# A change to a kernel

A Trainium2 kernel in Tile. Each change is traced through the code before it is run; then its result is given, and at the end why.

## The inputs

From the reference program:

~~~python
D_MODEL = 2048
BATCH = 1
SEQ = 256
DEPTH = 1
PLE_DIM = 256
MIX_W = D_MODEL
HGRN_W = MIX_W // 2
CONV_W = MIX_W - HGRN_W
HGRN_HEAD_DIM = 128
HGRN_HEADS = HGRN_W // HGRN_HEAD_DIM
HGRN_CHUNK = 64
CONV_K = 3
CONV_GROUPS = 8
D_FF = 5632
EPS = 1e-6
MIX_IN = 4 * HGRN_W + 3 * CONV_W
SPLITS = [HGRN_W, 2 * HGRN_W, 3 * HGRN_W, 4 * HGRN_W,
          4 * HGRN_W + CONV_W, 4 * HGRN_W + 2 * CONV_W]
kernel_name = "hymba_hgrn2_shortconv_macaron"
_first_inputs = setup_inputs
_narrow_inputs = setup_inputs
~~~

The reference program's inputs, by name, type and shape:

~~~text
x: float32 [1, 256, 2048]
p: float32 [1, 1, 256, 256]
norm_ffn1: float32 [1, 2048]
ffn1_gate: float32 [1, 2048, 5632]
ffn1_up: float32 [1, 2048, 5632]
ffn1_down: float32 [1, 5632, 2048]
norm_mix: float32 [1, 2048]
w_in: float32 [1, 2048, 7168]
conv_w: float32 [1, 3, 1024]
hgrn_lb_logits: float32 [2, 1024]
hgrn_norm: float32 [1, 128]
conv_norm: float32 [1, 1024]
w_out: float32 [1, 2048, 2048]
norm_ffn2: float32 [1, 2048]
ffn2_gate: float32 [1, 2048, 5632]
ffn2_up: float32 [1, 2048, 5632]
ffn2_down: float32 [1, 5632, 2048]
norm_ple: float32 [1, 2048]
w_ple: float32 [1, 256, 2048]
w_ple_gate: float32 [1, 2048, 2048]
norm_final: float32 [2048]
~~~

## The kernel

This version passes the check below.

~~~python
from contextlib import ExitStack
import concourse.bass as bass
import concourse.tile as tile
from concourse import mybir
from concourse._compat import with_exitstack
F32 = mybir.dt.float32
F32R = mybir.dt.float32r
I32 = mybir.dt.int32
AF = mybir.ActivationFunctionType
ALU = mybir.AluOpType
PSUM = bass.MemoryType.PSUM
P = 128
T = 256
T2 = 2 * T
NB = 16
NF = 44
NH = 8
EPS = 1e-6
MAGIC = float(0x5F3759DF)
STAGES = (2, 8, 32)
HW = 2 * NH
NM = 64 + 192 * len(STAGES)
C_FFN1, C_MIX, C_FFN2, C_PLE, C_FIN = 0, 16, 32, 48, 64
C_HN, C_CN, C_CW, C_LB, C_SEL, C_ID = 80, 81, 89, 113, 129, 139
NCST = C_ID + P
RAW_BUFS = 3
LOAD_AHEAD = 3
SPLIT_AHEAD = 2
class Step:
    def __init__(self, src, nk, mm, epi=None):
        self.src, self.nk, self.mm, self.epi = src, nk, mm, epi
        self.hooks = []
        self.before = self.after = None
@with_exitstack
def kernel_body(
    ctx: ExitStack, tc: tile.TileContext,
    xT, pT, cst_d, masks_d, w_first, w1g, w1u, w1d, w_in, w_i, w_out, w2g, w2u, w2d, w_pe, w_pg, out,
):
    nc = tc.nc
    V, A, TE = nc.vector, nc.scalar, nc.tensor
    const = ctx.enter_context(tc.tile_pool(name="const", bufs=1))
    wpool = ctx.enter_context(tc.tile_pool(name="wpool", bufs=4))
    tmp = ctx.enter_context(tc.tile_pool(name="tmp", bufs=2))
    psum = ctx.enter_context(tc.tile_pool(name="psum", bufs=8, space=PSUM))
    hT = const.tile([P, NB, T], F32, name="hT")
    xs = const.tile([P, NB, T2], F32R, name="xs")
    cst = const.tile([P, NCST], F32, name="cst")
    ones = const.tile([P, P], F32, name="ones")
    ones_r = const.tile([P, P], F32R, name="ones_r")
    sel = const.tile([P, 2 * P], F32R, name="sel")
    acc = const.tile([P, T], F32, name="acc")
    rb = const.tile([P, T], F32, name="rb")
    rt = const.tile([P, 2], F32, name="rt")
    lb = const.tile([P, NH], F32, name="lb")
    oml = const.tile([P, NH], F32, name="oml")
    ident = cst[:, C_ID:C_ID + P]
    def tt(shape=(P, T), dtype=F32, tag="t", bufs=6):
        return tmp.tile(list(shape), dtype, tag=tag, name=tag, bufs=bufs)
    def new_raw(s):
        s.raw = wpool.tile([P, NB, P], F32, tag="raw", name="raw", bufs=RAW_BUFS)
    def new_parts(s):
        s.half = s.nk // 2
        s.parts = [tuple(wpool.tile([P, NB // 2, P], F32R, tag=t, name=t) for t in ("hi", "lo"))
                   for _ in range(2)]
    def load_piece(s, a, b):
        nc.sync.dma_start(s.raw[:, a:b, :], s.src[:, a:b, :])
    def split_piece(s, a, b):
        hi, lo = s.parts[a // s.half]
        r, sl = s.raw[:, a:b, :], slice(a % s.half, a % s.half + b - a)
        A.activation(hi[:, sl, :], r, AF.Copy)
        V.tensor_tensor(lo[:, sl, :], r, hi[:, sl, :].bitcast(F32), ALU.subtract)
    def load(s, n=1):
        new_raw(s)
        for i in range(n):
            load_piece(s, i * s.nk // n, (i + 1) * s.nk // n)
    def split(s):
        new_parts(s)
        for k0 in (0, s.half):
            split_piece(s, k0, k0 + s.half)
    def product(hi, lo, m, ps, first, last):
        if not first:
            TE.matmul(ps[:, T:], lo, m[:, :T], start=False, stop=False)
        TE.matmul(ps, hi, m, start=first, stop=last)
        if first:
            TE.matmul(ps[:, T:], lo, m[:, :T], start=False, stop=False)
    def product_one(hi, lo, m, ps, first, last):
        TE.matmul(ps[:, :T], lo, m[:, :T], start=first, stop=False)
        TE.matmul(ps[:, :T], hi, m[:, T:], start=False, stop=False)
        TE.matmul(ps[:, :T], hi, m[:, :T], start=False, stop=last)
    def weights(s, k):
        hi, lo = s.parts[k // s.half]
        return hi[:, k % s.half, :], lo[:, k % s.half, :]
    def products(s, ps, rhs, start=True, stop=True, ks=None, one=False):
        ks = range(s.nk) if ks is None else ks
        f = product_one if one else product
        for i, k in enumerate(ks):
            f(*weights(s, k), rhs(k), ps, start and i == 0, stop and i == len(ks) - 1)
    def new_ps():
        return psum.tile([P, T2], F32, tag="ps", name="ps")
    def halves(ps):
        t = tt()
        A.activation(t, ps[:, T:], AF.Copy)
        V.tensor_tensor(t, ps[:, :T], t, ALU.add)
        return t
    def scaled(ps, dst=None):
        t = halves(ps)
        dst = t if dst is None else dst
        V.tensor_tensor(dst, t, rb, ALU.mult)
        return dst
    def sig(src):
        s = tt(tag="s", bufs=3)
        A.activation(s, src, AF.Sigmoid)
        return s
    def two(dst, src):
        A.activation(dst[:, :T], src, AF.Copy)
        V.tensor_tensor(dst[:, T:], src, dst[:, :T].bitcast(F32), ALU.subtract)
    def two_scaled(dst, src, col):
        A.activation(dst[:, :T], src, AF.Copy, scale=col)
        V.scalar_tensor_tensor(dst[:, T:], src, col, dst[:, :T].bitcast(F32), ALU.mult, ALU.subtract)
    def rsqrt(dst, v):
        V.tensor_scalar(dst.bitcast(I32), v.bitcast(I32), -0.5, MAGIC, ALU.mult, ALU.add)
        for _ in range(3):
            t = tt(shape=dst.shape)
            V.scalar_tensor_tensor(t, v, -0.5, dst, ALU.mult, ALU.mult)
            V.tensor_tensor(t, t, dst, ALU.mult)
            V.scalar_tensor_tensor(dst, t, 1.5, dst, ALU.add, ALU.mult)
    def square_sum(j):
        if j == 0:
            A.activation(acc, hT[:, 0, :], AF.Square)
        else:
            t = tt()
            A.activation(t, hT[:, j, :], AF.Square)
            V.tensor_tensor(acc, acc, t, ALU.add)
    def prep(j, c_gain):
        two_scaled(xs[:, j, :], hT[:, j, :], cst[:, c_gain + j:c_gain + j + 1])
    def row_scale():
        ps = new_ps()
        TE.matmul(ps[:, :T], ones, acc, start=True, stop=True)
        v = tt()
        V.tensor_scalar(v, ps[:, :T], 1.0 / (NB * P), EPS, ALU.mult, ALU.add)
        rsqrt(rb, v)
    def token_sum(ps, src, i, first, last):
        TE.matmul(ps[i][:, 0:1], src[:, i * P:(i + 1) * P], ones[:, 0:1], start=first, stop=last)
    def token_scale(ps):
        v = tt(shape=(P, 2), tag="v2", bufs=1)
        for i in range(2):
            V.tensor_scalar(v[:, i:i + 1], ps[i][:, 0:1], 1.0 / (NB * P), EPS, ALU.mult, ALU.add)
        rsqrt(rt, v)
    def residual(ps, j, c, c_gain, one=False):
        if one:
            V.scalar_tensor_tensor(hT[:, j, :], ps[:, :T], c, hT[:, j, :], ALU.mult, ALU.add)
            prep(j, c_gain)
            square_sum(j)
            return
        t = tt()
        A.activation(t, ps[:, T:], AF.Copy, scale=c)
        V.tensor_tensor(t, hT[:, j, :], t, ALU.add)
        V.scalar_tensor_tensor(hT[:, j, :], ps[:, :T], c, t, ALU.mult, ALU.add)
        prep(j, c_gain)
        square_sum(j)
    steps = []
    def at(i, f):
        steps[i].hooks.append(f)
    def add(*a, **k):
        steps.append(Step(*a, **k))
        return len(steps) - 1
    st = {}
    def gemm_in(epi, one=False):
        def mm(s):
            s.ps = new_ps()
            products(s, s.ps, lambda k: xs[:, k, :], one=one)
        return mm, (lambda s: epi(s.ps))
    def ffn(wg, wu, wd, c_next):
        def g_epi(ps):
            g = scaled(ps)
            s = sig(g)
            V.tensor_tensor(g, g, s, ALU.mult)
            st["g"] = g
        def u_epi(f):
            def epi(ps):
                u = scaled(ps)
                V.tensor_tensor(u, u, st["g"], ALU.mult)
                two(st["hid"][:, f, :], u)
            return epi
        i0 = len(steps)
        for f in range(NF):
            add(wg[f], NB, *gemm_in(g_epi))
            add(wu[f], NB, *gemm_in(u_epi(f)))
        def open_hid(s):
            st["pool"] = ExitStack()
            pool = st["pool"].enter_context(tc.tile_pool(name="hidp", bufs=1))
            st["hid"] = pool.tile([P, NF, T2], F32R, name="hid")
        def close_hid(s):
            st["pool"].close()
        steps[i0].before = open_hid
        for j in range(NB):
            for ci, (k0, n) in enumerate(((0, 16), (16, 16), (32, 12))):
                def mm(s, ci=ci, k0=k0, j=j):
                    if ci == 0:
                        st["d"] = new_ps()
                    products(s, st["d"], lambda k: st["hid"][:, k0 + k, :], start=ci == 0, stop=ci == 2,
                             one=j == NB - 1)
                epi = (lambda s, j=j: residual(st["d"], j, 0.5, c_next, j == NB - 1)) if ci == 2 else None
                add(wd[j][:, k0:k0 + n, :], n, mm, epi)
        steps[-1].after = close_hid
        return i0
    def mixer():
        i0 = len(steps)
        m = {}
        def open_mix(s):
            st["pool"] = ExitStack()
            m1 = st["pool"].enter_context(tc.tile_pool(name="mix1", bufs=1))
            m["Y"] = m1.tile([P, NH, T], F32, name="Y")
            m["Q"] = m1.tile([P, NH, T], F32, name="Q")
            m["masks"] = m1.tile([P, NM], F32, name="masks")
            m["m1"] = m1
            m["ub"] = [m1.tile([P, T + 2], F32, name=f"ub{i}") for i in range(2)]
            nc.sync.dma_start(m["masks"], masks_d)
            for u in m["ub"]:
                nc.gpsimd.memset(u[:, 0:2], 0.0)
            st["hg"] = ExitStack()
            m2 = st["hg"].enter_context(tc.tile_pool(name="mix2", bufs=1))
            m["K"] = m2.tile([P, NH, T], F32, name="K")
            m["f"] = m2.tile([P, NH * T], F32, name="f")
            m["t12"] = m2.tile([P, NH * T // 8], F32, name="t12")
            m["tot"] = [m2.tile([P, NH * T // n], F32, name=f"tot{n}") for n in (*STAGES, P)]
            m["V"] = m2.tile([P, 2, NH, P], F32, name="V")
            m["S"] = m2.tile([P, NH, 3, P], F32, name="S")
            m["M"] = m2.tile([P, HW, 192], F32, name="M")
            nc.gpsimd.memset(m["S"], 0.0)
        def close_hgrn():
            st["hg"].close()
            st["outp"] = ExitStack()
            m3 = st["outp"].enter_context(tc.tile_pool(name="mix3", bufs=1))
            m["out"] = m3.tile([P, NB, T2], F32R, name="mixout")
        def i_mm(kc):
            def mm(s):
                if kc == 0:
                    st["iv"] = new_ps(), new_ps()
                for k in range(4):
                    hi, lo = (t[:, 4 * (k % 2):4 * (k % 2) + 4, :].rearrange("p a c -> p (a c)")
                              for t in s.parts[k // 2])
                    for w, ps in enumerate(st["iv"]):
                        x = xs[:, 4 * kc + k, :]
                        x_hi, x_lo = x[:, w * P:(w + 1) * P], x[:, T + w * P:T + (w + 1) * P]
                        TE.matmul(ps, x_lo, hi, start=kc == 0 and k == 0, stop=False)
                        TE.matmul(ps, x_hi, lo, start=False, stop=False)
                        TE.matmul(ps, x_hi, hi, start=False, stop=kc == 3 and k == 3)
            return mm
        def i_epi(h0):
            for w, ps in enumerate(st["iv"]):
                A.activation(m["V"][:, w, h0:h0 + 4, :].rearrange("p h v -> p (h v)"), ps, AF.Copy,
                             scale=rt[:, w:w + 1])
        def q_of(h):
            return m["M"][:, 2 * h:2 * h + 2, :P]
        def windows(a):
            return a.rearrange("p (w t) -> p w t", w=2)
        def q_epi(h):
            def epi(ps):
                z = scaled(ps)
                V.tensor_tensor(q_of(h), windows(z), windows(sig(z)), ALU.mult)
            return epi
        def f_epi(h):
            def epi(ps):
                z = scaled(ps)
                s = sig(z)
                f = m["f"][:, h * T:(h + 1) * T]
                V.tensor_scalar(f, s, oml[:, h:h + 1], lb[:, h:h + 1], ALU.mult, ALU.add)
                A.activation(m["K"][:, h, :], f, AF.Copy, scale=-1.0, bias=1.0)
                V.tensor_tensor(windows(m["Q"][:, h, :]), q_of(h), windows(f), ALU.mult)
            return epi
        def pairs(a):
            return a.rearrange("p (b two) -> p b two", two=2)
        def base_moving():
            q = pairs(m["Q"].rearrange("p h t -> p (h t)"))
            A.activation(m["M"][:, :, P:], q[:, :, 1].rearrange("p (w b) -> p w b", w=HW), AF.Copy)
        def base_scores(h):
            ps = new_ps().rearrange("p (w t) -> p w t", w=2)
            for w in range(2):
                TE.matmul(ps[:, w, :192], m["K"][:, h, w * P:(w + 1) * P], m["M"][:, 2 * h + w, :],
                          start=True, stop=True)
            V.copy_predicated(m["S"][:, h, 0::2, :],
                              ident.bitcast(I32).unsqueeze(1).broadcast_to([P, 2, P]), ps[:, :, :P])
            V.copy_predicated(m["S"][:, h, 0::2, 1::2],
                              m["masks"][:, :64].bitcast(I32).unsqueeze(1).broadcast_to([P, 2, 64]),
                              ps[:, :, P:192])
        def base_update():
            f = pairs(m["f"])
            q = pairs(m["Q"].rearrange("p h t -> p (h t)"))
            k = pairs(m["K"].rearrange("p h t -> p (h t)"))
            V.tensor_tensor(q[:, :, 1], q[:, :, 1], f[:, :, 0], ALU.mult)
            V.tensor_tensor(m["tot"][0], f[:, :, 0], f[:, :, 1], ALU.mult)
            V.tensor_tensor(k[:, :, 0], k[:, :, 0], f[:, :, 1], ALU.mult)
        def fours(a, L):
            return a.rearrange("p h t -> p (h t)").rearrange("p (b j l) -> p b j l", j=4, l=L)
        def stage_moving(si):
            L = STAGES[si]
            n, nb = NH * T // (4 * L), P // (4 * L)
            t = m["tot"][si].rearrange("p (b j) -> p b j", j=4)
            t12 = m["t12"][:, :n]
            q = m["Q"].rearrange("p h (w t) -> p (h w) t", w=2).rearrange("p w (b j l) -> p w b j l", j=4, l=L)
            M = m["M"]
            A.activation(M[:, :, :96].rearrange("p w (b l) -> p w b l", b=nb),
                         q[:, :, :, 1:4, :].rearrange("p w b j l -> p w b (j l)"), AF.Copy)
            V.tensor_tensor(t12, t[:, :, 1], t[:, :, 2], ALU.mult)
            V.tensor_tensor(M[:, :, 160:].rearrange("p w (b l) -> p w b l", b=nb), q[:, :, :, 3, :],
                            t12.rearrange("p (w b) -> p w b", w=HW).unsqueeze(3).broadcast_to([P, HW, nb, L]),
                            ALU.mult)
            d2 = M[:, :, 96:160].rearrange("p w (b j l) -> p w b j l", b=nb, j=2)
            tw = m["tot"][si].rearrange("p (w b j) -> p w b j", w=HW, j=4)
            for j in range(2):
                V.tensor_tensor(d2[:, :, :, j, :], q[:, :, :, 2 + j, :],
                                tw[:, :, :, 1 + j:2 + j].broadcast_to([P, HW, nb, L]), ALU.mult)
        def stage_factors(si):
            n = NH * T // (4 * STAGES[si])
            t = m["tot"][si].rearrange("p (b j) -> p b j", j=4)
            t12 = m["t12"][:, :n]
            F = m["f"][:, :6 * n].rearrange("p (b j) -> p b j", j=6)
            A.activation(F[:, :, 0::5], t[:, :, 0::3], AF.Copy)
            V.tensor_tensor(F[:, :, 1::3], t[:, :, 0::2], t[:, :, 1::2], ALU.mult)
            V.tensor_tensor(F[:, :, 2:4], t[:, :, 0::3], t12.unsqueeze(2).broadcast_to([P, n, 2]), ALU.mult)
            V.tensor_tensor(m["tot"][si + 1], F[:, :, 1], F[:, :, 4], ALU.mult)
        def stage_scores(si, h):
            L = STAGES[si]
            nb = P // (4 * L)
            ps = new_ps().rearrange("p (w t) -> p w t", w=2)
            for w in range(2):
                TE.matmul(ps[:, w, :192], m["K"][:, h, w * P:(w + 1) * P], m["M"][:, 2 * h + w, :],
                          start=True, stop=True)
            c = 0
            for d in (1, 2, 3):
                n = 32 * (4 - d)
                dst = m["S"][:, h, 0::2, :].rearrange("p w (b l) -> p w b l", b=nb)[:, :, :, d * L:]
                msk = m["masks"][:, 64 + 192 * si + c:64 + 192 * si + c + n].bitcast(I32)
                V.copy_predicated(
                    dst, msk.rearrange("p (b l) -> p b l", b=nb).unsqueeze(1).broadcast_to([P, 2, nb, n // nb]),
                    ps[:, :, c:c + n].rearrange("p w (b l) -> p w b l", b=nb))
                c += n
        def stage_update(si, which):
            L = STAGES[si]
            n = NH * T // (4 * L)
            F = m["f"][:, :6 * n].rearrange("p (b j) -> p b j", j=6)
            a = fours(m[which], L)
            a = a[:, :, 1:4, :] if which == "Q" else a[:, :, 0:3, :]
            F = F[:, :, 0:3] if which == "Q" else F[:, :, 3:6]
            V.tensor_tensor(a, a, F.unsqueeze(3).broadcast_to([P, n, 3, L]), ALU.mult)
        def cross():
            for h0 in range(0, NH, 4):
                ps = new_ps().rearrange("p (h t) -> p h t", h=4)
                for h in range(4):
                    TE.matmul(ps[:, h, :], m["K"][:, h0 + h, :P], m["Q"][:, h0 + h, P:],
                              start=True, stop=True)
                A.activation(m["S"][:, h0:h0 + 4, 1, :], ps, AF.Copy)
        def pv(h0):
            ps = new_ps().rearrange("p (h t) -> p h t", h=2)
            for i in range(2):
                h = h0 + i
                TE.matmul(ps[:, i, :], m["V"][:, 0, h, :], m["S"][:, h, 0:2, :], start=True, stop=False)
                TE.matmul(ps[:, i, P:], m["V"][:, 1, h, :], m["S"][:, h, 2, :], start=False, stop=True)
            A.activation(m["Q"][:, h0:h0 + 2, :], ps, AF.Copy)
        def sq_parts(src):
            sq = tt()
            A.activation(sq, src, AF.Square)
            d = m["m1"].tile([P, T2], F32R, tag="sq", name="sq", bufs=2)
            two(d, sq)
            return d
        def stat(key, g, d, first, last):
            if first:
                st[key] = new_ps()
            e = sel[:, P - g:2 * P - g]
            TE.matmul(st[key][:, :T], e, d[:, :T], start=first, stop=False)
            TE.matmul(st[key][:, :T], e, d[:, T:], start=False, stop=last)
        def stat_done(key):
            v = tt()
            V.tensor_scalar(v, st[key][:, :T], 1.0 / P, EPS, ALU.mult, ALU.add)
            r = tt()
            rsqrt(r, v)
            rs = st["rs", key] = m["m1"].tile([P, T], F32R, tag="rs", name="rs", bufs=2)
            A.activation(rs, r, AF.Copy)
            V.tensor_scalar(r, r, cst[:, C_SEL + 9:C_SEL + 10], None, ALU.mult)
            V.scalar_tensor_tensor(rs, rs.bitcast(F32), cst[:, C_SEL + 8:C_SEL + 9], r, ALU.mult, ALU.add)
        def norm_rows(key, g):
            d = m["m1"].tile([P, T], F32R, tag="nr", name="nr", bufs=4)
            A.activation(d, st["rs", key].bitcast(F32), AF.Copy, scale=cst[:, C_SEL + g:C_SEL + g + 1])
            st["nr" + key, g] = d
        def norm(key, g, t):
            ps = new_ps()
            TE.matmul(ps[:, :T], ones_r, st["nr" + key, g], start=True, stop=True)
            V.tensor_tensor(t, ps[:, :T], t, ALU.mult)
        def c_epi(ps):
            st["c"] = scaled(ps)
        def v_epi(c):
            def epi(ps):
                u = m["ub"][c % 2]
                t = halves(ps)
                V.tensor_tensor(t, t, st["c"], ALU.mult)
                V.tensor_tensor(u[:, 2:], t, rb, ALU.mult)
                y = m["Y"][:, c, :]
                w = [cst[:, C_CW + j * NH + c:C_CW + j * NH + c + 1] for j in range(3)]
                V.tensor_scalar(y, u[:, 0:T], w[0], None, ALU.mult)
                V.scalar_tensor_tensor(y, u[:, 1:T + 1], w[1], y, ALU.mult, ALU.add)
                V.scalar_tensor_tensor(y, u[:, 2:T + 2], w[2], y, ALU.mult, ALU.add)
            return epi
        def b_epi(c):
            def epi(ps):
                t = scaled(ps)
                y = m["Y"][:, c, :]
                V.tensor_tensor(y, y, t, ALU.mult)
                st["sqy", c] = sq_parts(y)
            return epi
        def g_epi(h):
            def epi(ps):
                z = scaled(ps)
                s = sig(z)
                V.scalar_tensor_tensor(z, z, cst[:, C_HN:C_HN + 1], s, ALU.mult, ALU.mult)
                V.tensor_tensor(z, z, m["Q"][:, h, :], ALU.mult)
                two(m["out"][:, h, :], z)
            return epi
        for h0 in (0, 4):
            for kc in range(4):
                add(w_i[h0 + kc], NB, i_mm(kc), (lambda s, h0=h0: i_epi(h0)) if kc == 3 else None)
        for h in range(NH):
            add(w_in[h], NB, *gemm_in(q_epi(h)))
            add(w_in[NH + h], NB, *gemm_in(f_epi(h)))
        c0 = len(steps)
        for c in range(NH):
            add(w_in[5 * NH + c], NB, *gemm_in(c_epi))
            add(w_in[6 * NH + c], NB, *gemm_in(v_epi(c)))
            add(w_in[4 * NH + c], NB, *gemm_in(b_epi(c)))
        g0 = len(steps)
        for h in range(NH):
            add(w_in[3 * NH + h], NB, *gemm_in(g_epi(h)))
        steps[i0].before = open_mix
        def rt_hook():
            ps = new_ps(), new_ps()
            for i in range(2):
                token_sum(ps, acc, i, True, True)
            token_scale(ps)
        at(i0, rt_hook)
        at(c0, base_moving)
        for h in range(NH):
            at(c0 + 1 + h // 4, lambda h=h: base_scores(h))
        at(c0 + 2, base_update)
        k = c0 + 3
        for si in range(len(STAGES)):
            at(k, lambda si=si: stage_moving(si))
            if si:
                at(k, lambda si=si: stage_update(si - 1, "K"))
            at(k, lambda si=si: stage_factors(si))
            for h in range(NH):
                at(k + 1 + h // 4, lambda si=si, h=h: stage_scores(si, h))
            at(k + 1, lambda si=si: stage_update(si, "Q"))
            k += 3
        at(k - 1, lambda: stage_update(len(STAGES) - 1, "K"))
        at(k, cross)
        for h0 in range(0, NH, 2):
            def pv2(h0=h0):
                pv(h0)
                for h in (h0, h0 + 1):
                    st["sqo", h] = sq_parts(m["Q"][:, h, :])
            def stats2(h0=h0):
                for h in (h0, h0 + 1):
                    stat("o", h, st["sqo", h], h == 0, h == NH - 1)
            at(k + 1 + h0 // 2, pv2)
            at(k + 3 + h0 // 2, stats2)
        k += 6
        at(k, close_hgrn)
        at(k, lambda: stat_done("o"))
        for h in range(NH):
            at(k + 2 + h // 2, lambda h=h: norm_rows("o", h))
            at(k + 3 + h // 2, lambda h=h: norm("o", h, m["Q"][:, h, :]))
        assert k + 3 < g0
        def conv_out(key, c):
            y = m["Y"][:, c, :]
            norm(key, c, y)
            two_scaled(m["out"][:, NH + c, :], y, cst[:, C_CN + c:C_CN + c + 1])
        for c in range(NH):
            key = "y0" if c < 4 else "y1"
            at(c0 + 3 * c + 4, lambda c=c, key=key: stat(key, c, st["sqy", c], c % 4 == 0, c % 4 == 3))
            if c < 4:
                at(k + 1 + c, lambda c=c: norm_rows("y0", c))
                at(k + 2 + c, lambda c=c: conv_out("y0", c))
            else:
                at(g0 + 3 + c // 6, lambda c=c: norm_rows("y1", c))
                at(g0 + 4 + c // 6, lambda c=c: conv_out("y1", c))
        at(k - 2, lambda: stat_done("y0"))
        at(g0 + 1, lambda: stat_done("y1"))
        order = [*range(8, 16), *range(8)]
        for j in range(NB):
            def mm(s, j=j):
                s.ps = new_ps()
                products(s, s.ps, lambda k: m["out"][:, k, :], ks=order, one=j == NB - 1)
            add(w_out[j], NB, mm, lambda s, j=j: residual(s.ps, j, 1.0, C_FFN2, j == NB - 1))
        def close_mix(s):
            st["outp"].close()
            st["pool"].close()
        steps[-1].after = close_mix
        return i0
    def ple():
        i0 = len(steps)
        m = st["ple"] = {}
        def open_ple(s):
            st["pool"] = ExitStack()
            p1 = m["pool"] = st["pool"].enter_context(tc.tile_pool(name="ple1", bufs=1))
            m["p"] = p1.tile([P, 2, T], F32, name="p")
            m["px"] = p1.tile([P, 2, T2], F32R, name="px")
            m["w"] = p1.tile([P, NB, 2 * P], F32, name="wpe")
            m["pe"] = p1.tile([P, NB, T], F32, name="pe")
            m["hg"] = p1.tile([P, NB, T], F32, name="hg")
            nc.sync.dma_start(m["p"], pT)
            for j in (0, 8):
                nc.sync.dma_start(m["w"][:, j:j + 8, :], w_pe[:, j:j + 8, :])
        def p_parts():
            for k in range(2):
                two(m["px"][:, k, :], m["p"][:, k, :])
        def pe_parts(j):
            hi = m["pool"].tile([P, 2, 2 * P], F32R, tag="pwh", name="pwh", bufs=2)
            lo = m["pool"].tile([P, 2, 2 * P], F32R, tag="pwl", name="pwl", bufs=2)
            w = m["w"][:, j:j + 2, :]
            A.activation(hi, w, AF.Copy)
            V.tensor_tensor(lo, w, hi.bitcast(F32), ALU.subtract)
            st["pw", j] = hi, lo
        def pe_mm(j):
            hi, lo = st["pw", j - j % 2]
            ps = new_ps()
            for k in range(2):
                sl = slice(k * P, (k + 1) * P)
                product(hi[:, j % 2, sl], lo[:, j % 2, sl], m["px"][:, k, :], ps, k == 0, k == 1)
            t = tt()
            A.activation(t, ps[:, T:], AF.Copy)
            V.tensor_tensor(m["pe"][:, j, :], ps[:, :T], t, ALU.add)
        def gate_epi(j):
            def epi(ps):
                s = st["s", j] = m["pool"].tile([P, T], F32, tag="sg", name="sg", bufs=4)
                if j < NB - 1:
                    A.activation(s, scaled(ps), AF.Sigmoid)
                    return
                token_sums_first()
                z, sq, h, pe = tt(), tt(), hT[:, j, :], m["pe"][:, j, :]
                for i in range(2):
                    a = slice(i * P, (i + 1) * P)
                    V.tensor_tensor(z[:, a], ps[:, a], rb[:, a], ALU.mult)
                    A.activation(s[:, a], z[:, a], AF.Sigmoid)
                for i in range(2):
                    a = slice(i * P, (i + 1) * P)
                    V.tensor_tensor(s[:, a], s[:, a], pe[:, a], ALU.mult)
                    V.tensor_tensor(h[:, a], h[:, a], s[:, a], ALU.add)
                    A.activation(sq[:, a], h[:, a], AF.Square)
                    token_sum(st["ts"], sq, i, False, True)
                A.activation(m["hg"][:, j, :], h, AF.Copy, scale=cst[:, C_FIN + j:C_FIN + j + 1])
            return epi
        def token_sums_first():
            st["ts"] = new_ps(), new_ps()
            for i in range(2):
                token_sum(st["ts"], acc, i, True, False)
        def gated(j):
            s, h = st["s", j], hT[:, j, :]
            V.tensor_tensor(s, s, m["pe"][:, j, :], ALU.mult)
            V.tensor_tensor(h, h, s, ALU.add)
            square_sum(j)
            A.activation(m["hg"][:, j, :], h, AF.Copy, scale=cst[:, C_FIN + j:C_FIN + j + 1])
        for j in range(NB):
            add(w_pg[j], NB, *gemm_in(gate_epi(j), one=j == NB - 1))
        at(i0, p_parts)
        for j in range(0, NB, 2):
            at(i0 + 1 + j // 2, lambda j=j: pe_parts(j))
            for d in range(2):
                at(i0 + 2 + j // 2, lambda j=j + d: pe_mm(j))
        for j in range(NB - 1):
            at(i0 + max(j, 2 + j // 2), lambda j=j: gated(j))
        steps[i0].before = open_ple
        return i0
    i_f1 = ffn(w1g, w1u, w1d, C_MIX)
    i_mix = mixer()
    i_f2 = ffn(w2g, w2u, w2d, C_PLE)
    i_ple = ple()
    scale_at = {i_f1 + 4, i_mix, i_f2, i_ple}
    late = []
    nc.sync.dma_start(cst, cst_d)
    for i in range(2):
        steps[i].src = w_first[i]
        new_raw(steps[i])
        new_parts(steps[i])
    pieces = [(k, k + 2) for k in range(0, NB, 2)]
    for a, b in pieces:
        nc.sync.dma_start(hT[:, a:b, :], xT[:, a:b, :])
        load_piece(steps[a // 8], 2 * (a % 8), 2 * (a % 8) + 4)
    load(steps[2], 2)
    V.memset(ones, 1.0)
    A.activation(ones_r, ones, AF.Copy)
    selz = tt(shape=(P, T))
    V.memset(selz, 0.0)
    V.memset(selz[:, P:P + 1], 1.0)
    V.memset(selz[:, P + NH:P + NH + 1], 1.0)
    A.activation(sel, selz, AF.Copy)
    for i in range(2):
        steps[i].ps = new_ps()
    with tc.manual_schedule():
        for a, b in pieces:
            s = steps[a // 8]
            for j in range(a, b):
                prep(j, C_FFN1)
            split_piece(s, 2 * (a % 8), 2 * (a % 8) + 4)
            for k in range(a, b):
                for i in range(2):
                    product(*weights(s, 2 * (k % 8) + i), xs[:, k, :], steps[i].ps, k == 0, k == NB - 1)
        split(steps[2])
        load(steps[3])
        split(steps[3])
        sums = acc, rb
        for j in range(NB):
            sq = sums[j] if j < 2 else tt()
            A.activation(sq, hT[:, j, :], AF.Square)
            if j >= 2:
                V.tensor_tensor(sums[j % 2], sums[j % 2], sq, ALU.add)
        V.tensor_tensor(acc, acc, rb, ALU.add)
    def prologue():
        mx, e0, e1 = (tt(shape=(P, NH), tag="lbt", bufs=3) for _ in range(3))
        l0, l1 = cst[:, C_LB:C_LB + NH], cst[:, C_LB + NH:C_LB + 2 * NH]
        V.tensor_tensor(mx, l0, l1, ALU.max)
        V.tensor_tensor(e0, l0, mx, ALU.subtract)
        V.tensor_tensor(e1, l1, mx, ALU.subtract)
        A.activation(e0, e0, AF.Exp)
        A.activation(e1, e1, AF.Exp)
        V.tensor_tensor(e1, e0, e1, ALU.add)
        V.reciprocal(e1, e1)
        V.tensor_tensor(lb, e0, e1, ALU.mult)
        V.tensor_scalar(oml, lb, -1.0, 1.0, ALU.mult, ALU.add)
    n = len(steps)
    for i, s in enumerate(steps):
        if 0 < i < n - LOAD_AHEAD:
            load(steps[i + LOAD_AHEAD])
        if 1 < i < n - SPLIT_AHEAD:
            split(steps[i + SPLIT_AHEAD])
        if s.before:
            s.before(s)
        if i > 1:
            s.mm(s)
        if i == 0:
            prologue()
        if i in scale_at:
            row_scale()
            while late:
                late.pop(0)()
        if i < 4:
            late.append(lambda s=s: s.epi(s))
        elif s.epi:
            s.epi(s)
        for f in s.hooks:
            f()
        if s.after:
            s.after(s)
    m = st["ple"]
    ps = st["ts"]
    token_scale(ps)
    dg = tt()
    for i in range(2):
        V.tensor_scalar(dg[:, i * P:(i + 1) * P], ident, rt[:, i:i + 1], None, ALU.mult)
    ps = new_ps()
    TE.matmul(ps[:, :T], ones, dg, start=True, stop=True)
    for a, b in ((0, 1), (1, 3), (3, 6), (6, 9), (9, 12), (12, 16)):
        o = m["hg"][:, a:b, :]
        V.tensor_tensor(o, o, ps[:, :T].unsqueeze(1).broadcast_to([P, b - a, T]), ALU.mult)
        nc.sync.dma_start(out[:, a:b, :], o)
    st["pool"].close()
def kernel(**inputs):
    import numpy as np
    import concourse.bacc as bacc
    from concourse.bass_utils import run_bass_kernel_spmd
    a = {k: np.asarray(v) for k, v in inputs.items()}
    def cols(w):
        k, n = w.shape
        return np.ascontiguousarray(w.reshape(k // P, P, n // P, P).transpose(2, 1, 0, 3))
    def vec(v):
        return v.reshape(-1, P).T
    s = np.arange(P)
    masks = [s[:, None] == 2 * np.arange(64)[None, :]]
    for L in STAGES:
        for d in (1, 2, 3):
            t = s[s % (4 * L) >= d * L]
            masks.append((s // L)[:, None] == (t // L - d)[None, :])
    masks = np.concatenate(masks, 1).astype(np.float32)
    row, g = np.arange(P)[:, None], np.arange(NH)[None, :]
    pick = np.concatenate([(row == g) | (row == NH + g), row < NH, row >= NH], 1).astype(np.float32)
    pick[:, NH] -= pick[:, NH + 1]
    cst = np.concatenate(
        [vec(a["norm_ffn1"][0]), vec(a["norm_mix"][0]), vec(a["norm_ffn2"][0]), vec(a["norm_ple"][0]),
         vec(a["norm_final"]), vec(a["hgrn_norm"][0]), vec(a["conv_norm"][0]),
         vec(a["conv_w"][0].reshape(-1)), vec(a["hgrn_lb_logits"].reshape(-1)), pick,
         np.eye(P, dtype=np.float32)], axis=1)
    w_pe = cols(a["w_ple"][0]).reshape(NB, P, 2 * P).transpose(1, 0, 2)
    w_first = np.stack([a[k][0][:, :P].reshape(2, 8, P, P) for k in ("ffn1_gate", "ffn1_up")], 3)
    w_first = w_first.transpose(0, 2, 1, 3, 4).reshape(2, P, NB, P)
    w_i = a["w_in"][0][:, 2 * NH * P:3 * NH * P].reshape(4, 4, P, 2, 4 * P).transpose(3, 0, 2, 1, 4)
    arrays = {
        "xT": a["x"][0].T.reshape(NB, P, T).transpose(1, 0, 2),
        "pT": a["p"][0, 0].T.reshape(2, P, T).transpose(1, 0, 2),
        "cst": cst, "masks": masks,
        "w_first": w_first,
        "w1g": cols(a["ffn1_gate"][0]), "w1u": cols(a["ffn1_up"][0]), "w1d": cols(a["ffn1_down"][0]),
        "w_in": cols(a["w_in"][0]), "w_i": w_i.reshape(8, P, NB, P), "w_out": cols(a["w_out"][0]),
        "w2g": cols(a["ffn2_gate"][0]), "w2u": cols(a["ffn2_up"][0]), "w2d": cols(a["ffn2_down"][0]),
        "w_pe": w_pe, "w_pg": cols(a["w_ple_gate"][0]),
    }
    arrays = {k: np.ascontiguousarray(v) for k, v in arrays.items()}
    nc = bacc.Bacc("TRN2", target_bir_lowering=False, num_devices=1)
    args = [nc.dram_tensor(k, v.shape, mybir.dt.from_np(v.dtype), kind="ExternalInput").ap()
            for k, v in arrays.items()]
    args.append(nc.dram_tensor("out_0_dram", (P, NB, T), F32, kind="ExternalOutput").ap())
    with tile.TileContext(nc) as tc:
        kernel_body(tc, *args)
    r = run_bass_kernel_spmd(nc, [arrays], core_ids=[0])
    got = r.results[0]["out_0_dram"]
    return np.ascontiguousarray(got.transpose(1, 0, 2).reshape(NB * P, T).T).reshape(1, T, NB * P)
~~~

## The check

Each version is built for the chip and then run in the instruction-level simulator with its race detector on. The run must end, and the outputs must be finite and agree with the reference within bounds. A version can fail by a data race, a semaphore race, a deadlock, NaN or inf, wrong values, a read of memory that it has not written, or a refusal by the build. The simulator fills memory that was never written with NaN and refuses most reads of bytes that still belong to an earlier tile. Tile gives a tile its slot at its first write; tiles of one tag take their slots in the order in which the code first writes them, while other ready work may be reordered; a deadlock over slots is found when the kernel is built.

## Change 1, to the kernel above

~~~diff
--- before.py
+++ after.py
@@ -23,6 +23,9 @@
 C_FFN1, C_MIX, C_FFN2, C_PLE, C_FIN = 0, 16, 32, 48, 64
 C_HN, C_CN, C_CW, C_LB, C_SEL, C_ID = 80, 81, 89, 113, 129, 139
 NCST = C_ID + P
+CHUNKS = ((8, 0), (12, 4), (12, 4), (12, 4))
+NS = 4
+NK2 = NB // 2
 RAW_BUFS = 3
 LOAD_AHEAD = 3
 SPLIT_AHEAD = 2
@@ -30,18 +33,19 @@
     def __init__(self, src, nk, mm, epi=None):
         self.src, self.nk, self.mm, self.epi = src, nk, mm, epi
         self.hooks = []
-        self.before = self.after = None
+        self.before = self.after = self.ld = self.sp = None
 @with_exitstack
 def kernel_body(
     ctx: ExitStack, tc: tile.TileContext,
-    xT, pT, cst_d, masks_d, w_first, w1g, w1u, w1d, w_in, w_i, w_out, w2g, w2u, w2d, w_pe, w_pg, out,
+    xT, pT, cst_d, masks_d, w_first, w1g, w1u, w1s, w1d, w_in, w_i, w_out, w2g, w2u, w2s, w2d, w_pe, w_pg, out,
 ):
     nc = tc.nc
     V, A, TE = nc.vector, nc.scalar, nc.tensor
     const = ctx.enter_context(tc.tile_pool(name="const", bufs=1))
     wpool = ctx.enter_context(tc.tile_pool(name="wpool", bufs=4))
     tmp = ctx.enter_context(tc.tile_pool(name="tmp", bufs=2))
-    psum = ctx.enter_context(tc.tile_pool(name="psum", bufs=8, space=PSUM))
+    psum = ctx.enter_context(tc.tile_pool(name="psum", bufs=1, space=PSUM))
+    dram = ctx.enter_context(tc.tile_pool(name="dram", bufs=1, space=bass.MemoryType.DRAM))
     hT = const.tile([P, NB, T], F32, name="hT")
     xs = const.tile([P, NB, T2], F32R, name="xs")
     cst = const.tile([P, NCST], F32, name="cst")
@@ -51,6 +55,7 @@
     acc = const.tile([P, T], F32, name="acc")
     rb = const.tile([P, T], F32, name="rb")
     rt = const.tile([P, 2], F32, name="rt")
+    rho = const.tile([P, P], F32, name="rho")
     lb = const.tile([P, NH], F32, name="lb")
     oml = const.tile([P, NH], F32, name="oml")
     ident = cst[:, C_ID:C_ID + P]
@@ -59,9 +64,9 @@
     def new_raw(s):
         s.raw = wpool.tile([P, NB, P], F32, tag="raw", name="raw", bufs=RAW_BUFS)
     def new_parts(s):
-        s.half = s.nk // 2
+        s.half = s.nk // 2 if s.nk > 8 else s.nk
         s.parts = [tuple(wpool.tile([P, NB // 2, P], F32R, tag=t, name=t) for t in ("hi", "lo"))
-                   for _ in range(2)]
+                   for _ in range(s.nk // s.half)]
     def load_piece(s, a, b):
         nc.sync.dma_start(s.raw[:, a:b, :], s.src[:, a:b, :])
     def split_piece(s, a, b):
@@ -70,12 +75,18 @@
         A.activation(hi[:, sl, :], r, AF.Copy)
         V.tensor_tensor(lo[:, sl, :], r, hi[:, sl, :].bitcast(F32), ALU.subtract)
     def load(s, n=1):
+        if s.ld:
+            return s.ld(s)
+        if s.src is None:
+            return
         new_raw(s)
         for i in range(n):
             load_piece(s, i * s.nk // n, (i + 1) * s.nk // n)
     def split(s):
+        if s.sp:
+            return s.sp(s)
         new_parts(s)
-        for k0 in (0, s.half):
+        for k0 in range(0, s.nk, s.half):
             split_piece(s, k0, k0 + s.half)
     def product(hi, lo, m, ps, first, last):
         if not first:
@@ -95,8 +106,12 @@
         f = product_one if one else product
         for i, k in enumerate(ks):
             f(*weights(s, k), rhs(k), ps, start and i == 0, stop and i == len(ks) - 1)
+    banks = {"free": list(range(8)), "n": 0}
+    def bank(b):
+        return psum.tile([P, T2], F32, tag=f"b{b}", name="ps", bufs=1)
     def new_ps():
-        return psum.tile([P, T2], F32, tag="ps", name="ps")
+        banks["n"] += 1
+        return bank(banks["free"][banks["n"] % len(banks["free"])])
     def halves(ps):
         t = tt()
         A.activation(t, ps[:, T:], AF.Copy)
@@ -146,16 +161,18 @@
         for i in range(2):
             V.tensor_scalar(v[:, i:i + 1], ps[i][:, 0:1], 1.0 / (NB * P), EPS, ALU.mult, ALU.add)
         rsqrt(rt, v)
+    def partial(ps, j, c):
+        t = tt()
+        A.activation(t, ps[:, T:], AF.Copy, scale=c)
+        V.tensor_tensor(t, hT[:, j, :], t, ALU.add)
+        V.scalar_tensor_tensor(hT[:, j, :], ps[:, :T], c, t, ALU.mult, ALU.add)
     def residual(ps, j, c, c_gain, one=False):
         if one:
             V.scalar_tensor_tensor(hT[:, j, :], ps[:, :T], c, hT[:, j, :], ALU.mult, ALU.add)
             prep(j, c_gain)
             square_sum(j)
             return
-        t = tt()
-        A.activation(t, ps[:, T:], AF.Copy, scale=c)
-        V.tensor_tensor(t, hT[:, j, :], t, ALU.add)
-        V.scalar_tensor_tensor(hT[:, j, :], ps[:, :T], c, t, ALU.mult, ALU.add)
+        partial(ps, j, c)
         prep(j, c_gain)
         square_sum(j)
     steps = []
@@ -170,38 +187,184 @@
             s.ps = new_ps()
             products(s, s.ps, lambda k: xs[:, k, :], one=one)
         return mm, (lambda s: epi(s.ps))
-    def ffn(wg, wu, wd, c_next):
+    FA, FB = ("P1", "P2", "P6"), ("P5", "P3", "P7", "P4")
+    FORMS = {"P4": 0, "P5": 1, "P6": 2, "P7": 3, "P3": 4}
+    def rows():
+        ps = new_ps(), new_ps()
+        for i in range(2):
+            token_sum(ps, acc, i, True, True)
+        token_scale(ps)
+        V.reciprocal(rho, rb[:, :P])
+        V.tensor_tensor(rho, rb[:, P:], rho, ALU.mult)
+    def forms(kp, c_gain, sd):
+        pool = st["spool"]
+        a = pool.tile([P, 5, P], F32, tag="e", name="fa", bufs=5)
+        f = pool.tile([P, 5, P], F32, tag="e", name="ff", bufs=5)
+        x = pool.tile([P, 2, 5, P], F32R, tag="xf", name="xf", bufs=2)
+        for i in range(2):
+            j = 2 * kp + i
+            A.activation(a[:, 2 * i:2 * i + 2, :].rearrange("p a t -> p (a t)"), hT[:, j, :], AF.Copy,
+                         scale=cst[:, c_gain + j:c_gain + j + 1])
+        a11, a21, a12 = a[:, 0, :], a[:, 1, :], a[:, 2, :]
+        V.tensor_tensor(a21, a21, rho, ALU.mult)
+        V.tensor_tensor(f[:, 0, :], a[:, 3, :], rho, ALU.mult)
+        V.tensor_tensor(f[:, 1, :], a21, f[:, 0, :], ALU.subtract)
+        V.tensor_tensor(f[:, 2, :], f[:, 1, :], a11, ALU.subtract)
+        V.tensor_tensor(f[:, 3, :], a11, a21, ALU.subtract)
+        V.tensor_tensor(f[:, 4, :], a12, f[:, 2, :], ALU.add)
+        A.activation(x[:, 0], f, AF.Copy)
+        V.tensor_tensor(x[:, 1], f, x[:, 0].bitcast(F32), ALU.subtract)
+        nc.gpsimd.dma_start(sd[:, kp, :], x.rearrange("p a f t -> p (a f t)").bitcast(F32))
+    def seven(ws, sd, finish):
+        res, g = [], {}
+        def stationary(kp, p):
+            if p in ("P1", "P2"):
+                x = xs[:, 2 * kp + (p == "P2"), :]
+                return x[:, :P], x[:, T:T + P]
+            i = FORMS[p]
+            x = g["xf", kp].bitcast(F32R)
+            return x[:, i * P:(i + 1) * P], x[:, (5 + i) * P:(6 + i) * P]
+        def mm(kp, names, key):
+            def f(s):
+                if kp == 0 and key == "a":
+                    banks["free"] = [7]
+                    for b, p in enumerate(("P1", "P2", "P6", "P5", "P3", "P7", "P4")):
+                        g[p] = bank(b)
+                hi, lo = g[key, kp]
+                for i, p in enumerate(names):
+                    x_hi, x_lo = stationary(kp, p)
+                    TE.matmul(g[p], x_lo, hi[:, i, :], start=kp == 0, stop=False)
+                    TE.matmul(g[p], x_hi, hi[:, i, :], start=False, stop=False)
+                    TE.matmul(g[p], x_hi, lo[:, i, :], start=False, stop=kp == NK2 - 1)
+            return f
+        def ld(kp):
+            def f(s):
+                pool = st["spool"]
+                r = g["raw", kp] = pool.tile([P, 4, T2], F32, tag="sraw", name="sraw", bufs=1)
+                nc.sync.dma_start(r, ws[kp])
+                x = g["xf", kp] = pool.tile([P, 10 * P], F32, tag="xf", name="xf", bufs=2)
+                nc.sync.dma_start(x, sd[:, kp, :])
+            return f
+        def pieces(hi, lo, todo):
+            for sl, src in todo:
+                A.activation(hi[:, sl, :], src, AF.Copy)
+                V.tensor_tensor(lo[:, sl, :], src, hi[:, sl, :].bitcast(F32), ALU.subtract)
+        def sp_a(kp):
+            def f(s):
+                pool, r = st["spool"], g["raw", kp]
+                t = g["t", kp] = pool.tile([P, 3, T2], F32, tag="st", name="st", bufs=1)
+                hi, lo = g["a", kp] = tuple(pool.tile([P, 3, T2], F32R, tag="a" + n, name="a" + n, bufs=1)
+                                            for n in ("hi", "lo"))
+                pieces(hi, lo, [(slice(0, 2), r[:, 0:2, :])])
+                V.tensor_tensor(t[:, 0:2, :], r[:, 0:3:2, :], r[:, 3:4, :].broadcast_to([P, 2, T2]), ALU.add)
+                V.tensor_tensor(t[:, 2, :], t[:, 0, :], r[:, 2, :], ALU.add)
+                V.tensor_tensor(r[:, 3, :], t[:, 2, :], r[:, 1, :], ALU.add)
+                pieces(hi, lo, [(2, t[:, 2, :])])
+            return f
+        def sp_b(kp):
+            def f(s):
+                pool, r, t = st["spool"], g["raw", kp], g["t", kp]
+                hi, lo = g["b", kp] = tuple(pool.tile([P, 4, T2], F32R, tag="b" + n, name="b" + n, bufs=1)
+                                            for n in ("hi", "lo"))
+                pieces(hi, lo, [(slice(0, 3, 2), t[:, 0:2, :]), (slice(1, 4, 2), r[:, 2:4, :])])
+            return f
+        def epi(s):
+            banks["free"] = [7, *range(7)]
+            pool = st["spool"]
+            def e():
+                return pool.tile([P, 5 * P], F32, tag="e", name="e", bufs=5)[:, :T2]
+            def silu_mul(c, u):
+                y = e()
+                A.activation(y, c, AF.Sigmoid, scale=rt[:, 0:1])
+                V.scalar_tensor_tensor(c, c, rt[:, 0:1], y, ALU.mult, ALU.mult)
+                V.scalar_tensor_tensor(c, u, rt[:, 0:1], c, ALU.mult, ALU.mult)
+            a, c0, v = e(), e(), e()
+            A.activation(a, g["P1"], AF.Copy)
+            V.tensor_tensor(c0, g["P2"], a, ALU.add)
+            V.tensor_tensor(a, g["P6"], a, ALU.add)
+            V.tensor_tensor(v, g["P5"], a, ALU.subtract)
+            V.tensor_tensor(v, g["P3"], v, ALU.add)
+            silu_mul(c0, v)
+            V.tensor_tensor(a, g["P7"], a, ALU.add)
+            c1 = e()
+            V.tensor_tensor(c1, g["P4"], a, ALU.add)
+            V.tensor_tensor(a, g["P5"], a, ALU.subtract)
+            silu_mul(c1, a)
+            finish(c0, c1)
+        for kp in range(NK2):
+            for key, names, sp in (("a", FA, sp_a), ("b", FB, sp_b)):
+                s = Step(None, 0, mm(kp, names, key), epi if key == "b" and kp == NK2 - 1 else None)
+                s.sp = sp(kp)
+                s.ld = ld(kp) if key == "a" else None
+                res.append(s)
+        return res
+    def ffn(wg, wu, wsd, wd, c_gain, c_next, name):
+        sd = dram.tile([P, NK2, 10 * P], F32, name="forms" + name)
         def g_epi(ps):
             g = scaled(ps)
             s = sig(g)
             V.tensor_tensor(g, g, s, ALU.mult)
             st["g"] = g
-        def u_epi(f):
+        def u_epi(k):
             def epi(ps):
                 u = scaled(ps)
                 V.tensor_tensor(u, u, st["g"], ALU.mult)
-                two(st["hid"][:, f, :], u)
+                two(st["hid"][:, k, :], u)
             return epi
+        def turn(k0, c):
+            for k in range(0, NS, 2):
+                ps = new_ps()
+                for i in range(2):
+                    for w in range(2):
+                        o = i * T + w * P
+                        TE.transpose(ps[:, o:o + P], c[w][:, (k + i) * P:(k + i + 1) * P], ident)
+                d = st["hid"][:, k0 + k:k0 + k + 2, :]
+                p = ps.rearrange("p (k t) -> p k t", k=2)
+                A.activation(d[:, :, :T], p, AF.Copy)
+                V.tensor_tensor(d[:, :, T:], p, d[:, :, :T].bitcast(F32), ALU.subtract)
         i0 = len(steps)
-        for f in range(NF):
-            add(wg[f], NB, *gemm_in(g_epi))
-            add(wu[f], NB, *gemm_in(u_epi(f)))
+        f0 = ng = 0
+        for ci, (nf, ns) in enumerate(CHUNKS):
+            last = ci == len(CHUNKS) - 1
+            std = []
+            for k in range(ns, nf):
+                std.append(Step(wg[f0 + k], NB, *gemm_in(g_epi)))
+                std.append(Step(wu[f0 + k], NB, *gemm_in(u_epi(k))))
+            if ns:
+                got = []
+                h = seven(wsd[ng], sd, lambda *c, got=got: got.extend(c))
+                ng += 1
+                seq, std = [*h[:2]], std
+                for x in h[2:]:
+                    seq += [std.pop(0), x]
+                seq += std
+                seq[-1].hooks.append(lambda got=got: turn(0, got))
+                steps.extend(seq)
+            else:
+                steps.extend(std)
+            order = [*range(ns, nf), *range(ns)]
+            for j in range(NB):
+                one = last and j == NB - 1
+                def mm(s, j=j, order=order, one=one):
+                    s.ps = new_ps()
+                    products(s, s.ps, lambda k: st["hid"][:, k, :], ks=order, one=one)
+                def epi(s, j=j, last=last, one=one):
+                    if last:
+                        residual(s.ps, j, 0.5, c_next, one)
+                    else:
+                        partial(s.ps, j, 0.5)
+                add(wd[j][:, f0:f0 + nf, :], nf, mm, epi)
+            f0 += nf
+        at(i0 + 5, rows)
+        for kp in range(NK2):
+            at(i0 + 6 + kp, lambda kp=kp: forms(kp, c_gain, sd))
         def open_hid(s):
             st["pool"] = ExitStack()
-            pool = st["pool"].enter_context(tc.tile_pool(name="hidp", bufs=1))
-            st["hid"] = pool.tile([P, NF, T2], F32R, name="hid")
+            pool = st["spool"] = st["pool"].enter_context(tc.tile_pool(name="hidp", bufs=1))
+            st["hid"] = pool.tile([P, max(n for n, _ in CHUNKS), T2], F32R, name="hid")
         def close_hid(s):
             st["pool"].close()
         steps[i0].before = open_hid
-        for j in range(NB):
-            for ci, (k0, n) in enumerate(((0, 16), (16, 16), (32, 12))):
-                def mm(s, ci=ci, k0=k0, j=j):
-                    if ci == 0:
-                        st["d"] = new_ps()
-                    products(s, st["d"], lambda k: st["hid"][:, k0 + k, :], start=ci == 0, stop=ci == 2,
-                             one=j == NB - 1)
-                epi = (lambda s, j=j: residual(st["d"], j, 0.5, c_next, j == NB - 1)) if ci == 2 else None
-                add(wd[j][:, k0:k0 + n, :], n, mm, epi)
         steps[-1].after = close_hid
         return i0
     def mixer():
@@ -570,9 +733,9 @@
             at(i0 + max(j, 2 + j // 2), lambda j=j: gated(j))
         steps[i0].before = open_ple
         return i0
-    i_f1 = ffn(w1g, w1u, w1d, C_MIX)
+    i_f1 = ffn(w1g, w1u, w1s, w1d, C_FFN1, C_MIX, "1")
     i_mix = mixer()
-    i_f2 = ffn(w2g, w2u, w2d, C_PLE)
+    i_f2 = ffn(w2g, w2u, w2s, w2d, C_FFN2, C_PLE, "2")
     i_ple = ple()
     scale_at = {i_f1 + 4, i_mix, i_f2, i_ple}
     late = []
@@ -688,6 +851,14 @@
          vec(a["norm_final"]), vec(a["hgrn_norm"][0]), vec(a["conv_norm"][0]),
          vec(a["conv_w"][0].reshape(-1)), vec(a["hgrn_lb_logits"].reshape(-1)), pick,
          np.eye(P, dtype=np.float32)], axis=1)
+    def sevens(gate, up):
+        res, f0 = [], 0
+        for nf, ns in CHUNKS:
+            if ns:
+                g, u = (w[:, f0 * P:(f0 + NS) * P].reshape(NK2, 2, P, NS * P) for w in (gate, up))
+                res.append(np.stack([g[:, 0], g[:, 1], u[:, 1], u[:, 0]], 2))
+            f0 += nf
+        return np.stack(res)
     w_pe = cols(a["w_ple"][0]).reshape(NB, P, 2 * P).transpose(1, 0, 2)
     w_first = np.stack([a[k][0][:, :P].reshape(2, 8, P, P) for k in ("ffn1_gate", "ffn1_up")], 3)
     w_first = w_first.transpose(0, 2, 1, 3, 4).reshape(2, P, NB, P)
@@ -697,9 +868,9 @@
         "pT": a["p"][0, 0].T.reshape(2, P, T).transpose(1, 0, 2),
         "cst": cst, "masks": masks,
         "w_first": w_first,
-        "w1g": cols(a["ffn1_gate"][0]), "w1u": cols(a["ffn1_up"][0]), "w1d": cols(a["ffn1_down"][0]),
+        "w1g": cols(a["ffn1_gate"][0]), "w1u": cols(a["ffn1_up"][0]), "w1s": sevens(a["ffn1_gate"][0], a["ffn1_up"][0]), "w1d": cols(a["ffn1_down"][0]),
         "w_in": cols(a["w_in"][0]), "w_i": w_i.reshape(8, P, NB, P), "w_out": cols(a["w_out"][0]),
-        "w2g": cols(a["ffn2_gate"][0]), "w2u": cols(a["ffn2_up"][0]), "w2d": cols(a["ffn2_down"][0]),
+        "w2g": cols(a["ffn2_gate"][0]), "w2u": cols(a["ffn2_up"][0]), "w2s": sevens(a["ffn2_gate"][0], a["ffn2_up"][0]), "w2d": cols(a["ffn2_down"][0]),
         "w_pe": w_pe, "w_pg": cols(a["w_ple_gate"][0]),
     }
     arrays = {k: np.ascontiguousarray(v) for k, v in arrays.items()}
~~~

### Trace

**Step 1. Diff, in order.**
- `CHUNKS`, `NS`, `NK2`: each FFN becomes chunks of 8, 12, 12, 12 hidden blocks, the last three with 4 "seven" blocks.
- `Step.ld/sp`: custom load and split. New arguments `w1s`, `w2s`.
- `psum`: pool `bufs=1`. `new_ps` now names tag `b{bank}` by a counter, one slot per tag. A `dram` pool is added.
- `rho`: a [P,P] constant.
- `new_parts`, `load`, `split`: handle nk of 8 and 12, and steps without a source.
- `partial`: factored out of `residual`.
- `rows`, `forms`, `seven`: seven-product scheme with tags `e`, `xf`, `sraw`, `st`, `ahi/alo`, `bhi/blo` in `hidp`, and banks 0–6.
- `ffn`: rebuilt, `hid` shrinks to 12 blocks, `turn` transposes.
- Host: `sevens` packs the weights.

**Step 2. SBUF space, in bytes per partition.**
- const: 16384 + 32768 + 1088 + 512 + 512 + 1024 + 1024 + 1024 + 32 + 512 + 32 + 32 = 54944.
- wpool: 24576 + 16384 + 16384 = 57344.
- tmp: 6144 + 3072 + 32 + 96 = 9344.
- hidp: hid 24576, e 12800, xf 10240, sraw 8192, st 6144, a 12288, b 16384 = 90624.

The sum is 212256. The Trainium skill's SBUF page gives 224 − 16, about 208 KiB usable, which is about 212,800, so roughly 550 bytes remain. The mixer's pools need about 86912, less than hidp. Space holds.

**Step 3. Split shapes.** nk=8 gives half 8 and one pair of parts; nk=12 gives half 6 and two; nk=16 stays at 8. `weights` uses `k // s.half`, so nk=12, k=11 reads part 1, column 5. The chunks sum to 44. No fault.

**Step 4. Slots in `seven`.** The sequence is a0, b0, s0, a1, s1, b1, s2, a2, …: a_k at 4k−1, b_k at 4k+1, b7 at 29, s15 at 31. `ld` runs 3 iterations ahead, `sp` 2 ahead.
- `sraw`, one slot: ld(1) at 0 follows sp_b(0) at −1; ld(2) at 4 follows sp_b(1) at 3.
- `ahi`: sp_a(1) at 1 follows the a0 matmuls at 0. `bhi`: sp_b(1) at 3 follows b0 at 1.
- `xf`, two slots: ld(2) at 4 reuses slot 0 after b0 at 1.
- Last trip: sp_b(7) at 27 follows b6 at 25.

The first seven step is step 32, so `st["spool"]` is open when ld(0) runs at 29. These orders are consistent.

**Step 5. Tag `e` in `epi`.** Order: a, c0, v, y, c1, y2, with five slots. Does y2 need the slot of a, which is read later? By y2, both v and y have had their last read, so two slots can be free. Whether slots come from a free pool or rotate: the scheduler description says a free pool, and tag `t` confirms it. At step c0+18, `st["c"]` is live across five `t` tiles of `stat_done("o")`, and a seventh tile follows with six slots. No cycle here.

**Step 6. Banks within the FFN.** At a0 `banks["free"] = [7]`, and the interleaved standard steps pass one at a time through bank 7; `epi` at b7 restores eight entries. The seven groups hold banks 0–6, one group per bank, so no `first_mm` in one clears another's bits, which the Trainium skill's PSUM page warns about. Down steps live for one step each. Fine.

**Step 7. Banks in the mixer.** Every tile now goes to `free[n % 8]` with `bufs=1`. Does any PSUM tile stay live over eight later `new_ps` calls? `st["iv"]` sees only the row scale and the two tiles of `rt_hook`: three. The statistics tile of key `y0` lives longer. It is made by `stat(key, c, ..., c % 4 == 0, ...)` at c0+4 for c=0, written again at c0+7, c0+10 and c0+13, and read by `stat_done("y0")` at `k - 2`. Here k is c0+12 after the stage loop, then c0+18, so the read is at c0+16.

Count from that tile, number n0. The stage hooks at c0+4 were registered before the stat hook, so n0 is the last call of that step.
- c0+5: GEMM n0+1; `stage_scores(0, 4..7)` n0+2 to n0+5.
- c0+6: GEMM n0+6.
- c0+7: GEMM n0+7; `stage_scores(1, 0)` n0+8.

So n0+8, call it X, carries the same tag as the live `y0` tile, and there is one slot. X cannot get its first write before `stat_done("y0")` has read the statistics tile.

**Step 8. Can reordering postpone X until then?** Other work may go ahead, so the dependencies of `stat_done("y0")` must be followed. The squares for c=1, 2, 3 need the GEMMs through c0+11. Continuing: c0+7 ends at n0+11; c0+8 is n0+12, with scores n0+13 to n0+16; c0+9 is n0+17; c0+10 is n0+18, with scores n0+19 to n0+22; c0+11 is n0+23. Predecessors in tag: n0+17 after n0+9, n0+18 after n0+10, n0+23 after n0+15; these are stage-1 scores that do not wait for X. So all four stat writes could run without X.

The read remains: `v = tt()` followed by `V.tensor_scalar(v, st[key][:, :T], ...)`. v has tag `t`, and tiles of a tag are first written in code order. Earlier `t` tiles include those of `sq_parts(m["Q"][:, h, :])` from `pv2` at c0+13. They read `m["Q"]` after `pv(0)`, whose matmul reads `m["S"][:, 0, 0:2, :]`. That S is written by the predicated copies of `stage_scores(1, 0)`, from X.

A second path agrees: c0+12's GEMM is n0+28, after n0+20, a stage-2 score. Stage 2 needs `stage_moving(2)`, which overwrites `m["M"]` after X's matmul reads it. The `t` tile of that `c_epi` also precedes v.

The ring is X → release of `y0` → first write of v → `t` tile of `sq_parts` → `pv(0)` → S of head 0 → X. In the earlier version, eight slots under one tag let later tiles take other free banks.

**Step 9. Remaining places.** `rows` runs at i0+5, after the row scale at i0+4, so `rb` and `acc` are written. `forms` writes `sd[:, kp]` at i0+6 to i0+13, and the reads begin at i0+29. `turn` reads c0 and c1 after `epi` at b7, 2 steps earlier. The F32 tile loaded by DMA and bitcast to F32R in `stationary` holds values that were rounded before storage; whether the builder objects to the bitcast is not shown by the printed lines.

**Step 10. Weighing.** The slot cycle on the `y0` bank holds on every schedule, because both tag orders are fixed, and the build meets it. The narrow SBUF margin and the F32R bitcast are only possible refusals. The expected failure is a deadlock over PSUM slots in the mixer, found at build.

Verdict before the run: it deadlocks (chance of passing: 4 in 100).

### Result

The version deadlocked.

~~~text
DeadlockException: Deadlock detected!
Tile ps_8755 (needed by I-8756, InstMatmult from kernel.py::491) is waiting for a slot of tag 'b1' of pool 'psum' (bufs=1); all of that tag's slots are held by ps_8567.
Tile hi_9133 (needed by I-9137, InstActivation from kernel.py::75) is waiting for a slot of tag 'hi' (without tag= or offset=, a tile's tag is its name) of pool 'wpool' (bufs=4); all of that tag's slots are held by hi_8918, hi_8920, hi_9074, hi_9076.
Tile raw_9269 (needed by I-9270, InstDMACopy from kernel.py::71) is waiting for a slot of tag 'raw' (without tag= or offset=, a tile's tag is its name) of pool 'wpool' (bufs=3); all of that tag's slots are held by raw_9072, raw_9131, raw_9200.
If the tiles on a line above must be live at the same time, raise bufs= for their tag or give some of them another tag.
  line 881, in kernel: with tile.TileContext(nc) as tc:
~~~

## Trying a fix

Steps 7 and 8 found this ring. Line 491 is the `TE.matmul` of `stage_scores`; its tile ps_8755 waits for `b1`, bufs=1, held by ps_8567, which fits the `y0` statistics tile. The `hi` and `raw` lines are likely waits behind it. Keys `o` and `y1` also span many steps, so all three need banks outside the rotation.

~~~diff
--- before.py
+++ after.py
@@ -530,5 +530,6 @@
         def stat(key, g, d, first, last):
             if first:
-                st[key] = new_ps()
+                st["bank", key] = banks["free"].pop(0)
+                st[key] = bank(st["bank", key])
             e = sel[:, P - g:2 * P - g]
             TE.matmul(st[key][:, :T], e, d[:, :T], start=first, stop=False)
@@ -537,4 +538,5 @@
             v = tt()
             V.tensor_scalar(v, st[key][:, :T], 1.0 / P, EPS, ALU.mult, ALU.add)
+            banks["free"].append(st["bank", key])
             r = tt()
             rsqrt(r, v)
~~~

Each statistics tile takes its bank out of `free` until its read is written, so no rotating tile queues behind it. At c0+16 three are reserved at once, which leaves five banks; every other mixer tile there is finished inside its own step. The bank order then agrees with code order. Remaining risks are faults that the deadlock hid: the `F32R` bitcast of DMA-loaded forms, the margin of roughly 550 bytes, and numerical bounds. Chance of passing: 77 in 100.

The patched version passed the check.

The pass confirms that keeping `y0`, `o` and `y1` out of the rotation removes the deadlock; the patched version was not run on a chip. The patch cures the fault at the price of banks for the rotation: five are left at c0+16. "so all three need banks outside the rotation" is too strong: in the failing version six `new_ps` calls follow `o` before its read, fewer than the eight of a full turn. The eighth after `y1` falls at c0+21, before its read at c0+25.

## Why change 1 failed

A tile under a tag with `bufs=1` waits for one particular predecessor, so a tile that lives over a full turn of the rotation blocks its successor. The ring closes through tag `t`, because tiles of one tag are first written in code order, a rule from the check's description. Before the change, eight slots under the one tag `ps` let a new tile take any free slot, so the long-lived `y0` tile blocked no particular successor.

On a chip. The build stops while the instructions are being ordered, so no program exists and nothing reaches a chip.

The trace in hindsight. The forecast before the run was right. Steps 7 and 8 decided it: "n0+8, call it X, carries the same tag as the live `y0` tile". Both hold.

Step 9 puts the row scale at i0+4, which holds for the first FFN only: `scale_at` lists `i_f2` itself, so the second FFN's row scale runs at i0, still before `rows`.

The SBUF total of 212256 bytes recounts exactly. The patched version leaves every SBUF tile as it was and passed, so the margin of roughly 550 bytes was sufficient. It also keeps the line with `g["xf", kp].bitcast(F32R)`, so the bitcast, which step 9 left open and step 10 listed as a possible refusal, was accepted. Step 4's "a_k at 4k−1" holds from k=1 on; a0 is at 0, as its list shows, and the slot orders there stand. Step 5's free-pool reading is borne out: the five-slot `e` tag is unchanged in the patched version and got through both FFNs, where a strict rotation would have made y2 wait for a.

To carry over. When a shared pool of PSUM slots is replaced by a round-robin of single-slot tags, count the allocations made during the life of each long-lived accumulator. If the count reaches the rotation length, follow whether its last read depends, through another tag's write order too, on the tile that wants its slot.
